# A change to a kernel

A Trainium2 kernel in raw Bass. Each change is traced through the code before it is run; then its result is given, and at the end why.

## The inputs

From the reference program:

~~~python
D_MODEL = 1024
BATCH = 1
SEQ = 256
DEPTH = 2
GRID_W = 64
CTX_LEN = 256
N_MIXERS = 4
ALPHA = (2 * DEPTH) ** 0.25
BETA = (8 * DEPTH) ** -0.25
LN_EPS = 1e-5
SHORT_CONV = 3
MOD_CHUNKS = 6
HY_ORDER = 2
HY_BANDS = 8
HY_EMB = 1 + 2 * HY_BANDS
HY_FILTER_W = 64
HY_TARGET = 1e-2
HY_FAST = 0.3
HY_SLOW = 1.5
RW_HEAD = 64
RW_HEADS = D_MODEL // RW_HEAD
RW_DECAY_LORA = 64
RW_AAA_LORA = 64
RW_GATE_LORA = 160
RW_GN_EPS = 64e-5
SSD_INNER = 2 * D_MODEL
SSD_HEAD = 64
SSD_HEADS = SSD_INNER // SSD_HEAD
SSD_STATE = 128
SSD_GROUPS = 4
SSD_CHUNK = 64
GDN_HEAD = 128
GDN_QK_HEADS = D_MODEL // GDN_HEAD
GDN_V_HEADS = 2 * GDN_QK_HEADS
GDN_CHUNK = 64
FFN_DENSE = 2816
N_EXPERTS = 8
TOP_K = 2
FFN_EXPERT = 3584
F32 = jnp.float32
kernel_name = 'hybrid_hyena_rwkv7_ssd_gdn_moe_trunk'
~~~

The reference program's inputs, by name, type and shape:

~~~text
x: float32 [1, 256, 1024]
c: float32 [1, 1024]
ctx: float32 [1, 256, 1024]
c_ctx: float32 [1024]
mod_w: float32 [2, 1024, 6144]
mod_b: float32 [2, 6144]
ln_g: float32 [2, 2, 1024]
ln_b: float32 [2, 2, 1024]
hy_w_in: float32 [1024, 3072]
hy_b_in: float32 [3072]
hy_conv_w: float32 [3, 3072]
hy_conv_b: float32 [3072]
hy_f_w1: float32 [17, 64]
hy_f_b1: float32 [64]
hy_f_w2: float32 [64, 64]
hy_f_b2: float32 [64]
hy_f_freq: float32 [2, 64]
hy_f_w3: float32 [64, 4096]
hy_decay: float32 [4, 1024]
hy_skip: float32 [2, 1024]
hy_w_out: float32 [1024, 1024]
hy_b_out: float32 [1024]
rw_mu: float32 [6, 1024]
rw_w_rkv: float32 [3, 1024, 1024]
rw_w0: float32 [2, 1024]
rw_w1: float32 [2, 1024, 64]
rw_w2: float32 [2, 64, 1024]
rw_a0: float32 [2, 1024]
rw_a1: float32 [2, 1024, 64]
rw_a2: float32 [2, 64, 1024]
rw_g1: float32 [1024, 160]
rw_g2: float32 [160, 1024]
rw_k_k: float32 [1024]
rw_k_a: float32 [1024]
rw_r_k: float32 [16, 64]
rw_lnx_g: float32 [1024]
rw_lnx_b: float32 [1024]
rw_w_out: float32 [1024, 1024]
ssd_w_in: float32 [1024, 5184]
ssd_conv_w: float32 [3, 3072]
ssd_conv_b: float32 [3072]
ssd_dt_bias: float32 [2, 32]
ssd_A_log: float32 [2, 32]
ssd_d_skip: float32 [32]
ssd_norm_g: float32 [2048]
ssd_w_out: float32 [2048, 1024]
gdn_w_in: float32 [1024, 6208]
gdn_conv_w: float32 [3, 4096]
gdn_dt_bias: float32 [2, 16]
gdn_A_log: float32 [2, 16]
gdn_norm_g: float32 [128]
gdn_w_out: float32 [2048, 1024]
ffn_w13: float32 [1, 1024, 5632]
ffn_w2: float32 [1, 2816, 1024]
moe_router: float32 [1, 1024, 8]
moe_w13: float32 [1, 8, 1024, 7168]
moe_w2: float32 [1, 8, 3584, 1024]
~~~

## The kernel

This version passes the check below. Parts that the changes do not touch are left out, as marked.

~~~python
from contextlib import ExitStack
import math
import numpy as np
import concourse.bass as bass
from concourse import mybir
F32 = mybir.dt.float32
F32R = mybir.dt.float32r
I32 = mybir.dt.int32
U32 = mybir.dt.uint32
ALU = mybir.AluOpType
ACT = mybir.ActivationFunctionType
AXX = mybir.AxisListType.X
P = 128
D = 1024
KT = D // P
SEQ = 256
T = 2 * SEQ
# ... lines 18 to 60 left out
def constants():
    f64 = np.float64
    i = np.arange(P)
    ident = np.eye(P)
    mean = np.full((P, P), 1.0 / D)
    same_head = (i[:, None] // HN == i[None, :] // HN).astype(f64)
    common = np.concatenate([ident, mean, same_head, same_head / HN, np.ones((P, P)),
# ... lines 68 to 154 left out
    last = EC - 1
# ... lines 156 to 168 left out
    return dict(expert_products=pe, expert_copies=act, expert_vectors=dve)
# ... lines 170 to 178 left out
        self.eng, self.sem, self.n = eng, sem, 0
# ... lines 180 to 226 left out
def build(nc, a, out, consts):
    ctx = ExitStack()
    with ctx, nc.allow_non_contiguous_dma(reason="a few short columns"):
        sems = {}
        def sem(name):
            if name not in sems:
                sems[name] = ctx.enter_context(nc.semaphore(name))
            return sems[name]
        arena = ctx.enter_context(nc.sbuf_tensor("arena", [P, ARENA], F32))
        bank = [ctx.enter_context(nc.psum_tensor(f"bank{i}", [P, 512], F32)) for i in range(8)]
# ... lines 237 to 257 left out
        before, slot_no = common[:, 5 * P + N_EXP:6 * P + N_EXP], common[:, 6 * P + N_EXP:]
        ident, meanm, heads1, heads64, ones = (common[:, P * j:P * (j + 1)] for j in range(5))
# ... lines 260 to 267 left out
        XT = sb(KT, T)
# ... lines 269 to 307 left out
        SQ = sb(KT, T)
# ... lines 309 to 368 left out
        last = mark()
# ... lines 370 to 378 left out
        XTOK = sb(2, D)
# ... lines 380 to 383 left out
        most = sb(1)
        passes = sb(1).bitcast(I32)
# ... lines 386 to 390 left out
        diag = XT[:, :, 0:P]
# ... lines 392 to 408 left out
        pickT = split("pick_turned", mark() + 2 * D, 2, P)
# ... lines 410 to 414 left out
        slot_share = sb(8)
# ... lines 416 to 450 left out
        def settle(eng):
            eng.sem_inc(sem("settled"), 1)
# ... lines 453 to 465 left out
        def skip_to(eng, steps, name, item, done=None):
# ... lines 467 to 469 left out
            eng.sem_inc(sem(steps), names.index(name) - first)
# ... lines 471 to 475 left out
        def _(sp):
# ... lines 477 to 548 left out
            with sp.Fori(0, n_passes) as p:
# ... lines 550 to 563 left out
                sp.wait_ge(sem("routed"), 2)
                sp.reg_load(n_passes, passes[0:1, 0:1])
# ... lines 566 to 570 left out
        def _(pe):
# ... lines 572 to 577 left out
            for j, n in enumerate(ROW_FILL):
                last = pe.transpose(bank[0][:, j * P:j * P + n], rows[0:n, j, :], ident[0:n, 0:n])
# ... lines 580 to 595 left out
            def mod_turn(layer):
                pe.wait_ge(sem("mod_taken"), 6 * (layer + 1))
                picked = ident.rearrange("p (g r) -> p g r", r=32)[:, :, 0:2]
# ... lines 599 to 606 left out
            for n in range(2):
# ... lines 608 to 632 left out
                for o in range(8):
                    c, f, half = o // 4, o // 2 % 2, o % 2
                    if o >= 4:
                        pe.wait_ge(sem("spectrum_taken"), 8 * n + o - 3)
                    for tt in range(2):
                        last = pe.matmul(bank[o % 4][:, :], fwd[:, tt, c * SEQ + f * P:c * SEQ + (f + 1) * P],
                                         kcs[:, c, tt, half * 512:half * 512 + 512], start=(tt == 0), stop=(tt == 1))
                    last.then_inc(sem("spectrum_full"), 1)
                if n == 0:
                    pe.wait_ge(sem("window"), 8)
                    for k in range(KT):
                        if k >= 2:
                            pe.wait_ge(sem("x_taken"), k - 1)
                        for t in range(NB):
                            last = pe.transpose(bank[4 + k % 2][:, t * P:(t + 1) * P], xin[:, t, k * P:(k + 1) * P], ident)
                        last.then_inc(sem("x_turned"), 1)
            mod_turn(0)
# ... lines 650 to 661 stand in the diff
                pe.wait_ge(sem("conv_done"), m + 1)
                if m >= 2:
                    pe.wait_ge(sem("v_taken"), m - 1)
                for t in range(NB):
                    last = pe.transpose(bank[4 + m % 2][:, t * P:(t + 1) * P], cv[m % 2][:, t * P:(t + 1) * P], ident)
                last.then_inc(sem("v_turned"), 1)
            for m in range(24):
                if m % 2 == 0:
                    s = rg.loaded_slot()
                if m >= 4:
                    pe.wait_ge(sem("proj_taken"), m - 3)
                w = ring[s].rearrange("p (k n) -> p k n", n=256)[:, :, (m % 2) * P:(m % 2 + 1) * P]
                for k in range(KT):
                    last = pe.matmul(bank[m % 4][:, :], w[:, k, :], UT[:, k, :], start=(k == 0), stop=(k == KT - 1))
                last.then_inc(sem("proj_full"), 1)
                if 1 <= m <= KT:
                    turn_v(m - 1)
# ... lines 679 to 708 left out
            def turn_z(g):
                half, s = g // 2, g % 2
                pe.wait_ge(sem("long_taken"), 4 * (g + 2))
                for tt in range(2):
                    for ct in range(4):
                        last = pe.transpose(bank[6 + tt][:, ct * P:(ct + 1) * P],
                                            X1[:, 4 * half + ct, s * SEQ + tt * P:s * SEQ + tt * P + P], ident)
# ... lines 716 to 734 left out
            pe.matmul(bank[ln_banks(1)[0]][:, :], meanm, SQ[:, 4, :], start=True, stop=False)
            pe.wait_ge(sem("residual_done"), 8)
            pe.matmul(bank[ln_banks(1)[0]][:, :], meanm, XT[:, KT - 1, :], start=False, stop=True)\
                .then_inc(sem("ln_mean"), 1)
            ln_var(1)
            def hidden(f):
# ... lines 741 to 743 left out
                pe.wait_ge(sem("hidden_taken"), f + 1)
# ... lines 745 to 756 left out
            pe.wait_ge(sem("hidden_taken"), FT + 2)
# ... lines 758 to 773 left out
            for j in range(3):
                pe.wait_ge(sem("mean_sum"), 6 + j + 1)
                pe.matmul(b, meanm, SQ[:, 4 + j, :], start=(j == 0), stop=False)
            for k in (6, 7):
                pe.wait_ge(sem("residual_done"), 8 + k + 1)
                last = pe.matmul(b, meanm, XT[:, k, :], start=False, stop=(k == 7))
            last.then_inc(sem("ln_mean"), 1)
            ln_var(2)
            pe.sem_inc(sem("pair_products"), len(STEPS["pair_products"]))
            pe.sem_inc(sem("ahead_products"), len(STEPS["ahead_products"]))
# ... lines 784 to 792 left out
            def lora_gate():
                pe.wait_ge(sem("xm_ready"), 4 * KT)
                for r0, r1 in ((0, P), (P, GATE_LORA)):
                    b = bank[2 + r0 // P]
                    for k in range(KT):
                        last = pe.matmul(b[0:r1 - r0, 0:SEQ], lg1[:, k, r0:r1], XM[:, k, 0:SEQ], start=(k == 0),
                                         stop=(k == KT - 1))
                last.then_inc(sem("lora_full"), 1)
            pe.wait_ge(sem("ld_table1"), 32)
            mm = pe.matmul
            def turn(b, src):
                for t in range(NB):
                    last = pe.transpose(bank[b][:, t * P:(t + 1) * P], src[:, t * P:(t + 1) * P], ident)
# ... lines 806 to 1049 left out
                    ahead_queries(i + 1, range(0, 4))
                else:
                    out_products(16, 19)
                step(pe, "pair_copies", "out_copy", i)
                mm(bank[4][:, 0:SEQ], heads64, YF, start=True, stop=True)\
                    .then_inc(sem("pair_products"), one("pair_products", "mean_sum"))
                if more:
                    ahead_queries(i + 1, range(4, KT))
                else:
                    out_products(19, 23)
                step(pe, "pair_copies", "square", i)
                mm(bank[5][:, 0:SEQ], heads64, YS, start=True, stop=True)\
                    .then_inc(sem("pair_products"), one("pair_products", "var_sum"))
                if more:
                    ahead_gate(i + 1)
                else:
                    out_products(23, OUT_TILES)
# ... lines 1067 to 1076 stand in the diff
                ahead_values(0, [k])
            pe.wait_ge(sem("xm_ready"), 6 * KT)
            ahead_queries(0, range(KT))
            pe.wait_ge(sem("lora_taken"), 4)
            ahead_gate(0)
            for i in range(KT - 1):
                pair(i, True)
            pair(KT - 1, False)
            pe.wait_ge(sem("pair_done"), 2)
            pe.sem_inc(sem("expert_products"), len(STEPS["expert_products"]))
            def mean3(n):
                pe.wait_ge(sem("residual_done"), 16 + n + 1)
                return pe.matmul(bank[ln_banks(3)[0]][:, 0:SEQ], meanm, XT[:, OUT_ORDER[n], seg[1]], start=(n == 0),
                                 stop=(n == KT - 1))
            for n, m in enumerate(OUT_ORDER):
                if n >= 4:
                    mean3(n - 4)
# ... lines 1094 to 1098 left out
            for k in range(KT):
                pe.wait_ge(sem("ln_square"), 16 + k + 1)
                last = pe.matmul(bank[ln_banks(3)[1]][:, 0:SEQ], meanm, SQ[:, k, 0:SEQ], start=(k == 0), stop=(k == KT - 1))
            last.then_inc(sem("ln_var"), 1)
            pe.wait_ge(sem("diag_ready"), 1)
            for half in range(2):
                last = pe.matmul(bank[half][:, :], ones, diag[:, 4 * half:4 * half + 4, :], start=True, stop=True)
            last.then_inc(sem("row_full"), 1)
            pe.wait_ge(sem("ld_router"), 16)
            for k in range(KT):
                pe.wait_ge(sem("u_ready"), 3 + k)
                last = pe.matmul(bank[4][0:N_EXP, 0:SEQ], rt_w[:, k, :], UT[:, k, seg[1]], start=(k == 0), stop=(k == KT - 1))
            last.then_inc(sem("logits_full"), 1)
            for tt in range(2):
                for k in range(KT):
                    last = pe.transpose(bank[(6, 7, 2, 3)[2 * tt + k // 4]][:, (k % 4) * P:(k % 4) * P + P],
                                        UT[:, k, SEQ + tt * P:SEQ + tt * P + P], ident)
                if tt == 0:
                    last.then_inc(sem("tok_full"), 1)
                    pe.wait_ge(sem("logits_turned"), 1)
                    for t in range(2):
                        turned = pe.transpose(bank[5][:, t * N_EXP:(t + 1) * N_EXP], logit_t[0:N_EXP, t * P:(t + 1) * P],
# ... lines 1121 to 1126 stand in the diff
            pe.matmul(places[:, 8:16], ones, chosen[:, 0, :], start=True, stop=False)
            pe.matmul(places[:, 8:16], before, chosen[:, 1, :], start=False, stop=True)
            pe.matmul(places[:, 16:24], ones, chosen[:, 0, :], start=True, stop=False)
            pe.matmul(places[:, 16:24], ones, chosen[:, 1, :], start=False, stop=True).then_inc(sem("places_full"), 1)
            def gather(b0):
                for k in range(KT):
                    for tt in range(2):
                        last = pe.matmul(bank[b0 + k // 4][:, (k % 4) * P:(k % 4) * P + P],
                                         UTOK[:, tt, k * P:(k + 1) * P], pick[:, tt, :], start=(tt == 0), stop=(tt == 1))
                return last
            def hidden_products(kind, c, item):
                b0 = 0 if kind == "gate" else 2
                for n in range(PIECES):
                    step(pe, "expert_vectors", f"low_{kind}{c}_{n}", item)
                    s = LOADS.index((kind, c, n // 2)) % ERN
                    wh, wl = high_piece(kind, n), piece(kind, low[s], n // 2, n % 2)
                    for kk in range(2):
# ... lines 1144 to 1149 left out
                    last.then_inc(sem("expert_products"), 1)
            def turn_hidden(c, item):
                step(pe, "expert_vectors", f"h{c}", item)
                for f in range(EF):
                    last = pe.transpose(bank[6 + f // 4][:, (f % 4) * P:(f % 4) * P + P], HTOK[:, f * P:f * P + P], ident)
                spare = bank[7][:, 3 * P:4 * P]
                if c < 2:
                    last = pe.transpose(spare, pick[:, c, :], ident)
# ... lines 1158 to 1161 left out
                last.then_inc(sem("expert_products"), 1)
            def down_products(c, item):
                step(pe, "expert_vectors", f"hidden_low{c}", item)
                for n in range(PIECES):
                    step(pe, "expert_vectors", f"low_down{c}_{n}", item)
                    half, i_ = n // 2, n % 2
                    s = LOADS.index(("down", c, half)) % ERN
                    wh, wl = high_piece("down", n), piece("down", low[s], half, i_)
                    for f in range(4 * i_, EF if i_ else 4):
                        for x, w_ in ((HTH, wh), (HTH, wl), (HTL, wh)):
                            last = pe.matmul(bank[4 + half][:, :], x[:, f, :], w_[:, f - 4 * i_, :],
                                             start=(c == 0 and f == 0 and x is HTH and w_ is wh),
                                             stop=(c == EC - 1 and f == EF - 1 and x is HTL))
                    last.then_inc(sem("expert_products"), 1)
            def spread(item):
                step(pe, "expert_vectors", "yg_low", item)
                for o in range(4):
                    tt, half = divmod(o, 2)
# ... lines 1180 to 1195 stand in the diff
            with pe.Fori(0, n_passes) as p:
                with pe.Fori(0, N_EXP) as e:
                    item = p * N_EXP + e
                    for c in range(EC):
                        if c == 0:
                            step(pe, "expert_vectors", "xg_low", item)
                        else:
                            step(pe, "expert_copies", f"silu{c - 1}", item)
                        hidden_products("gate", c, item)
                        if c == 0:
                            spread(item)
                            step(pe, "expert_vectors", f"h{EC - 1}", item - 1)
                        else:
                            if c == 1:
                                step(pe, "expert_vectors", "added3", item)
                            turn_hidden(c - 1, item)
                        hidden_products("up", c, item)
# ... lines 1213 to 1218 left out
                    gather(0).then_inc(sem("expert_products"), 1)
# ... lines 1220 to 1223 left out
        def _(act):
# ... lines 1225 to 1247 left out
            def take_mod(layer, ch):
                act.wait_ge(sem("mod_full"), 24 * layer + 4 * ch + 4)
                act.copy(mod_rows[layer][:, ch, :], bank[6 + ch % 2][:, 0:256]).then_inc(sem("mod_taken"), 1)
            for n in range(2):
# ... lines 1252 to 1262 left out
                for o in range(8):
                    act.wait_ge(sem("spectrum_full"), 8 * n + o + 1)
                    c, f, half = o // 4, o // 2 % 2, o % 2
                    act.copy(KSP[:, 4 * n + 2 * c + f, half * 512:half * 512 + 512], bank[o % 4][:, :])\
                        .then_inc(sem("spectrum_taken"), 1)
                if n == 0:
                    for k in range(KT):
                        act.wait_ge(pe_x, k + 1)
                        act.copy(XT[:, k, :], bank[4 + k % 2][:, :]).then_inc(sem("x_taken"), 1)
            def ready_log():
                act.activation(eps[:, 4:5], eps[:, 0:1], ACT.Ln)
            def ln_squares(n):
                for j in range(4):
                    act.wait_ge(sem("ln_centred"), 8 * (n - 1) + 2 * j + 2)
                    act.activation(SQ[:, 2 * j:2 * j + 2, :], XT[:, 2 * j:2 * j + 2, :], ACT.Square)\
                        .then_inc(sem("ln_square"), 2)
# ... lines 1279 to 1284 left out
            for m in range(24):
# ... lines 1286 to 1290 left out
                if 1 <= m <= KT:
                    act.wait_ge(sem("v_turned"), m)
                    act.copy(ZT[:, :, (m - 1) * P:m * P], bank[4 + (m - 1) % 2][:, :].rearrange("p (t c) -> p t c", t=NB))\
# ... lines 1294 to 1296 left out
            for g in range(4):
                half, s = g // 2, g % 2
                for tt in range(2):
                    act.wait_ge(sem("z_turned"), 2 * g + tt + 1)
                    act.copy(ZT[:, 2 * s + tt, half * 512:half * 512 + 512], bank[6 + tt][:, :]).then_inc(sem("z_taken"), 1)
            rw = Ring(act, w_loaded)
            rw.n = ffn_start
            def upper(f):
                s = rw.loaded_slot()
                act.wait_ge(up_loaded[s], rw.it16 + 16 * ((rw.n - 1 - ffn_start) // RN + 1))
                if not isinstance(f, int) or f >= 2:
                    act.wait_ge(sem("hidden_taken"), f + 1)
                act.copy(WH[s % 2], ring[s].rearrange("p (c n) -> p c n", n=P)).then_inc(sem("ffn_high"), 1)
# ... lines 1310 to 1315 left out
            for j in range(4):
                act.wait_ge(sem("ln_scaled"), 2 * j + 2)
                for k in (2 * j, 2 * j + 1):
                    for s in range(2):
                        last = act.activation(UH[k // 4][:, k % 4, seg[s]], XT[:, k, seg[s]], ACT.Identity,
                                              bias=per_stream(fold_shift[0], k, s), scale=per_stream(fold_scale[0], k, s))
                last.then_inc(sem("u_high"), 1)
            def silu(f, j):
                act.wait_ge(sem("hidden_full"), f + 1)
                act.wait_ge(sem("sil_free"), f + 1)
# ... lines 1326 to 1328 left out
            for c in range(FT // 2):
                s = rw.loaded_slot()
                act.wait_ge(sem("hidden_full"), FT + c - 1)
                act.copy(WH[s % 2], ring[s].rearrange("p (c n) -> p c n", n=P)).then_inc(sem("ffn_high"), 1)
                act.wait_ge(sem("hidden_mult"), 2 * c + 2)
                act.copy(HH[c % 2], H[:, 2 * c:2 * c + 2, :]).then_inc(sem("ffn_high"), 1)
# ... lines 1335 to 1344 left out
            for j in range(4):
                act.wait_ge(sem("ln_scaled"), 8 + 2 * j + 2)
                for k in (2 * j, 2 * j + 1):
                    for s in range(2):
                        last = act.activation(UP[:, k, s, 1:SEQ + 1], XT[:, k, seg[s]], ACT.Identity,
# ... lines 1350 to 1361 left out
            act.copy(HA, bank[1][:, :]).then_inc(sem("lora_taken"), 1)
# ... lines 1363 to 1366 left out
            def lora_gate():
                act.wait_ge(sem("lora_full"), 3)
                act.activation(G1a, bank[2][:, 0:SEQ], ACT.Sigmoid).then_inc(sem("lora_taken"), 1)
                act.activation(G1b[0:32, :], bank[3][0:32, 0:SEQ], ACT.Sigmoid).then_inc(sem("lora_taken"), 1)
            def ahead_keys(j):
                step(act, "ahead_products", "keys", j)
                act.copy(Kf, bank[4][:, :]).then_inc(sem("ahead_copies"), one("ahead_copies", "key_copy"))
# ... lines 1374 to 1398 left out
            def ahead_values(j):
                step(act, "ahead_products", "values", j)
                act.copy(Vf, bank[6][:, :]).then_inc(sem("ahead_copies"), one("ahead_copies", "value_copy"))
            def ahead_queries(j):
                step(act, "ahead_products", "queries", j)
                act.copy(Rf, bank[7][:, 0:SEQ]).then_inc(sem("ahead_copies"), one("ahead_copies", "query_copy"))
            def ahead_gate(j):
                step(act, "ahead_products", "gate", j)
                act.copy(Gn, bank[6][:, 0:SEQ]).then_inc(sem("ahead_copies"), one("ahead_copies", "gate"))
            def pair(i, more):
                def first_copy(lv, h):
                    step(act, "pair_products", f"first_{lv}_{h}", i)
                    act.copy(YP[h].rearrange("p x c -> p (x c)"), bank[h][:, :])\
                        .then_inc(sem("pair_copies"), one("pair_copies", f"first_copy_{lv}_{h}"))
                def z_copy(h):
                    step(act, "pair_products", f"z_{h}", i)
                    act.copy(Q[:, 2 * h:2 * h + 2, :, C:P].rearrange("p d b c -> p (d b) c"),
                             bank[6 + h][:, :].rearrange("p (x c) -> p x c", c=C))\
                        .then_inc(sem("pair_copies"), one("pair_copies", f"z_copy_{h}"))
                for h in range(2):
                    step(act, "pair_vectors", f"joined_0_{h}", i)
                    act.copy(AB[h].rearrange("p x c -> p (x c)"), bank[h][:, :])\
                        .then_inc(sem("pair_copies"), one("pair_copies", f"score_copy_{h}"))
                for d in range(2):
                    step(act, "pair_products", f"a_turned_{d}", i)
                    act.copy(Q[:, d::2, :, 0:C], bank[6 + d][:, :].rearrange("p (b h c) -> p h b c", h=2, c=C))\
# ... lines 1425 to 1427 left out
                for d in range(2):
                    step(act, "pair_products", f"b_turned_{d}", i)
                    act.copy(Btok[d], b4(4 + d)).then_inc(sem("pair_copies"), one("pair_copies", f"b_copy_{d}"))
                first_copy(1, 0)
                step(act, "pair_products", "k_turned_0", i)
                act.copy(Ktok[0], b4(6)).then_inc(sem("pair_copies"), one("pair_copies", "k_copy_0"))
                first_copy(1, 1)
                step(act, "pair_products", "k_turned_1", i)
                act.copy(Ktok[1], b4(7)).then_inc(sem("pair_copies"), one("pair_copies", "k_copy_1"))
                step(act, "pair_products", "v_turned", i)
                act.copy(Vt, b4(5)).then_inc(sem("pair_copies"), one("pair_copies", "v_copy"))
# ... lines 1439 to 1450 left out
                for h in range(2):
                    for d in range(2):
                        step(act, "pair_products", f"wu_{h}{d}", i)
                        act.copy(Q[:, 2 * h + d, :, :], b4(h if d == 0 else 2 + h))\
# ... lines 1455 to 1460 left out
                for s_ in range(2):
                    last = act.copy(YF.rearrange("p (x c) -> p x c", c=C)[:, s_::2, :],
                                    bank[2 + s_][:, 0:2 * C].rearrange("p (x c) -> p x c", c=C))
                last.then_inc(sem("pair_copies"), one("pair_copies", "out_copy"))
                step(act, "pair_vectors", "centred", i)
                act.activation(YS, YN, ACT.Square).then_inc(sem("pair_copies"), one("pair_copies", "square"))
                if more:
                    ahead_queries(i + 1)
                step(act, "pair_products", "var_sum", i)
                act.activation(YS, bank[5][:, 0:SEQ], ACT.Ln, bias=eps[:, 1:2])\
                    .then_inc(sem("pair_copies"), one("pair_copies", "log_var"))
                step(act, "pair_copies", "log_var", i)
                act.activation(YS, YS, ACT.Exp, scale=-0.5).then_inc(sem("pair_copies"), one("pair_copies", "norm"))
                if more:
                    step(act, "pair_pool", "gate_copy", i)
                    ahead_gate(i + 1)
            act.sem_inc(sem("pair_copies"), len(STEPS["pair_copies"]))
            act.sem_inc(sem("ahead_copies"), len(STEPS["ahead_copies"]))
# ... lines 1479 to 1486 stand in the diff
            ahead_queries(0)
            ahead_gate(0)
            for i in range(KT - 1):
                pair(i, True)
            pair(KT - 1, False)
            ready_log()
            squares3 = SQ[:, :, 0:SEQ]
            for j in range(4):
                act.wait_ge(sem("ln_centred"), 16 + 2 * j + 2)
                act.activation(squares3[:, 2 * j:2 * j + 2, :], XT[:, 2 * j:2 * j + 2, seg[1]], ACT.Square)\
                    .then_inc(sem("ln_square"), 2)
            for name, row in (("ln_g", rowg), ("ln_b", rowb)):
                load("ld_last_rows", row, a[name][1, 1:2, :].partition_broadcast(P))
            ln_root(3, SEQ)
            act.wait_ge(sem("row_full"), 1)
            for half in range(2):
                act.copy(rowG[:, half * 512:half * 512 + 512], bank[half][:, :]).then_inc(sem("row_taken"), 1)
            for k in range(KT):
                act.wait_ge(sem("ln_scaled"), 16 + k + 1)
                act.activation(UT[:, k, seg[1]], XT[:, k, seg[1]], ACT.Identity, bias=mod_b[:, k:k + 1],
                               scale=mod_g[:, k:k + 1]).then_inc(sem("u_ready"), 1)
            for tt in range(2):
                act.wait_ge(sem("tok_full"), tt + 1)
                for h in range(2):
                    act.copy(UTOK[:, tt, h * 512:h * 512 + 512], bank[(6, 7, 2, 3)[2 * tt + h]][:, :])\
# ... lines 1512 to 1522 stand in the diff
                return last
            def hidden_high(c, item):
                step(act, "expert_products", f"turned{c}", item)
                if c < 2:
                    act.copy(pickT[:, c, :], bank[7][:, 3 * P:4 * P])
                for g, n in enumerate((4, EF - 4)):
                    last = act.copy(HTH[:, 4 * g:4 * g + n, :].rearrange("p a b -> p (a b)"), bank[6 + g][:, 0:n * P])
                last.then_inc(sem("expert_copies"), 1)
            def high_digits(kind, c, item, ns=range(PIECES)):
                for n in ns:
                    q = LOADS.index((kind, c, n // 2))
                    if n % 2 == 0:
                        act.wait_ge(sem(f"ew_loaded{q % ERN}"), 16 * len(LOADS) // ERN * item + 16 * (q // ERN + 1))
                    kind0, c0, half0 = LOADS[q - PIECES // 2]
                    step(act, "expert_products", f"{kind0}{c0}_{2 * half0 + n % 2}", item - (1 if q < PIECES // 2 else 0))
                    act.copy(high_piece(kind, n), piece(kind, ering[q % ERN], n // 2, n % 2))\
                        .then_inc(sem("expert_copies"), 1)
            def yield_high(item):
                step(act, "expert_products", f"down{EC - 1}_{PIECES - 1}", item - 1)
                for half in range(2):
                    last = act.activation(YGH[:, half, :], bank[4 + half][:, :], ACT.Copy, scale=slot_share[:, 0:1])
                last.then_inc(sem("expert_copies"), 1)
            act.sem_inc(sem("expert_copies"), len(STEPS["expert_copies"]))
            act.wait_ge(sem("routed"), 2)
            n_passes = act.value_load(passes[0:1, 0:1], min_val=1, max_val=2)
# ... lines 1548 to 1573 left out
            for tt in range(2):
                act.wait_ge(sem("fin_centred"), tt + 1)
                act.activation(XTOK[:, tt, :], OUT[:, tt, :], ACT.Square, accum_out=stat[:, tt, 1:2])\
# ... lines 1577 to 1581 left out
        def _(pool):
# ... lines 1583 to 1594 left out
            for k in range(KT):
                for s in range(2):
                    pool.tensor_scalar(XT[:, k, seg[s]], XT[:, k, seg[s]], float(ALPHA), per_stream(gate_bias, k, s),
# ... lines 1598 to 1610 left out
            for m in range(1, KT - 1):
# ... lines 1612 to 1614 left out
                pool.tensor_tensor(SQ[:, 4, :], XT[:, 0, :] if m == 1 else SQ[:, 4, :], XT[:, m, :], ALU.add)\
                    .then_inc(sem("mean_sum"), 1)
            for k in range(KT):
                pool.wait_ge(sem("u_low"), k // 2 + 1)
                pool.tensor_scalar(XT[:, k, :], XT[:, k, :], kept_scale[0][:, k:k + 1], kept_shift[0][:, k:k + 1],
                                   ALU.mult, ALU.add).then_inc(sem("x_scaled2"), 1)
            for j in range(3):
                pool.wait_ge(sem("residual_done"), 8 + 2 * j + 2)
                pool.tensor_tensor(SQ[:, 4 + j, :], XT[:, 2 * j, :], XT[:, 2 * j + 1, :], ALU.add)\
# ... lines 1624 to 1659 left out
            pool.sem_inc(sem("pair_finish"), len(STEPS["pair_finish"]))
            pool.sem_inc(sem("pair_pool"), len(STEPS["pair_pool"]) - 2)
            pool.sem_inc(sem("ahead_pool"), len(STEPS["ahead_pool"]))
# ... lines 1663 to 1672 left out
            for k in range(KT):
                pool.tensor_scalar(XT[:, k, seg[1]], XT[:, k, seg[1]], kept_scale[1][:, k:k + 1], kept_shift[1][:, k:k + 1],
                                   ALU.mult, ALU.add).then_inc(sem("x_scaled"), 1)
            pool.tensor_tensor(diag, ident.unsqueeze(1).to_broadcast([P, KT, P]),
                               modv[1][:, 5 * KT:6 * KT, 0:1].to_broadcast([P, KT, P]), ALU.mult)\
                .then_inc(sem("diag_ready"), 1)
            for k in range(KT):
                pool.wait_ge(sem("u_ready"), 3 + k)
                pool.tensor_scalar(XT[:, k, seg[1]], XT[:, k, seg[1]], col("ln_g", 2 * KT + k), col("ln_b", 2 * KT + k),
                                   ALU.mult, ALU.add).then_inc(sem("y_ready"), 1)
        @block.vector
        def _(dve):
# ... lines 1685 to 1691 left out
            magic = float(1.5 * 2 ** 23)
# ... lines 1693 to 1711 left out
            for n in range(2):
                for q in range(4):
# ... lines 1714 to 1729 left out
                    dve.sem_inc(sem("taps"), 1)
                    dve.sem_inc(sem("filter_taken"), 1)
# ... lines 1732 to 1746 left out
            def modulate(layer, first, streams=(0, 1)):
                for k in range(KT):
                    for s in streams:
                        last = dve.tensor_scalar(UT[:, k, seg[s]], XT[:, k, seg[s]], mv(layer, first + 1, k, s),
# ... lines 1751 to 1753 left out
            def fold(n, layer, first):
# ... lines 1755 to 1759 left out
                dve.tensor_scalar(kept_scale[n - 1], ln_row("ln_g", n), float(ALPHA), None, ALU.mult)
                dve.tensor_scalar(kept_shift[n - 1], ln_row("ln_b", n), float(ALPHA), None, ALU.mult)
                link(dve.tensor_tensor(fold_shift[n - 1], scale, b, ALU.mult))
                link(dve.tensor_tensor(fold_shift[n - 1], fold_shift[n - 1], shift, ALU.add))
            def residual(n, layer, gate, b0, banks):
                dve.wait_ge(sem(f"x_scaled{n}"), 16 if n == 1 else 8)
                for m in range(KT):
                    dve.wait_ge(sem("out_full"), 8 * (n - 1) + m + 1)
                    for s in range(2):
                        last = dve.scalar_tensor_tensor(out=XT[:, m, seg[s]], in0=bank[b0 + m % banks][:, seg[s]],
                                                        scalar=mv(layer, gate, m, s), in1=XT[:, m, seg[s]],
                                                        op0=ALU.mult, op1=ALU.add)
                    last.then_inc(sem("residual_done"), 1)
            def centre(n):
                dve.wait_ge(sem("ln_mean"), n)
                dve.wait_ge(sem("residual_done"), 8 * n)
                for j in range(4):
# ... lines 1777 to 1785 stand in the diff
                x = XT[:, 2 * j:2 * j + 2, :]
                dve.tensor_tensor(x, x, rstd.unsqueeze(1).to_broadcast([P, 2, T]), ALU.mult).then_inc(sem("ln_scaled"), 2)
            dve.wait_ge(sem("spectrum_full"), 16)
            modulate(0, 0)
            tile, first, n = ROWS["hy_b_out"]
            out_bias = vec[:, tile * P + first:tile * P + first + n]
            dve.tensor_tensor(gate_bias, modv[0][:, 2 * KT:3 * KT, :], out_bias.unsqueeze(2).to_broadcast([P, KT, 2]),
                              ALU.mult).then_inc(sem("folded"), 1)
            fold(1, 0, 3)
            tile, first, n = ROWS["rw_mu"]
            mu = vec[:, tile * P + first:tile * P + first + n]
            dve.tensor_scalar(mu_half, mu, 0.5, None, ALU.mult)
            dve.tensor_scalar(mu_rest, mu, -1.0, 1.0, ALU.mult, ALU.add)
            for p_ in pad:
                link(dve.memset(p_[:, :, 0:1], 0.0))
                link(dve.memset(p_[:, :, SEQ + 1:SEQ + 2], 0.0))
# ... lines 1802 to 1816 left out
            def products(g):
                n, half = g // 4, g // 2 % 2
                cs = slice(half * 512, half * 512 + 512)
                for f in range(2):
# ... lines 1821 to 1828 left out
                    dve.sem_inc(sem("bins_mult"), 1)
# ... lines 1830 to 1833 left out
                    dve.sem_inc(sem("bins_mult"), 1)
                    dve.sem_inc(sem("bins_taken"), 1)
# ... lines 1836 to 1841 left out
            def gating(g):
                n, half, s = g // 4, g // 2 % 2, g % 2
                X = [X1, X2][n]
                for ct in range(4):
                    dve.wait_ge(sem("long_full"), 4 * g + ct + 1)
                    x = X[:, 4 * half + ct, seg[s]].rearrange("p (t e) -> p e t", e=2)
                    dve.tensor_tensor(x, x, bank[4 + ct][:, 0:SEQ].rearrange("p (e t) -> p e t", e=2), ALU.mult)\
                        .then_inc(sem("long_taken"), 1)
            for g in range(8):
                products(g)
                real_sums(g)
                if g >= 1:
                    gating(g - 1)
            gating(7)
            residual(1, 0, 2, 0, 4)
            def lower(f, j):
                s = (ffn_start + j) % RN
                dve.wait_ge(sem("ffn_high"), f + 1)
# ... lines 1860 to 1865 stand in the diff
                dve.wait_ge(sem("ln_scaled"), 2 * j + 2)
                for k in (2 * j, 2 * j + 1):
                    for s in range(2):
                        last = dve.tensor_scalar(UT[:, k, seg[s]], XT[:, k, seg[s]], per_stream(fold_scale[0], k, s),
                                                 per_stream(fold_shift[0], k, s), ALU.mult, ALU.add)
                last.then_inc(sem("u_whole"), 1)
            def u_low(j):
                dve.wait_ge(sem("u_high"), j + 1)
                dve.wait_ge(sem("u_whole"), j + 1)
                g, c = j // 2, 2 * (j % 2)
                dve.tensor_tensor(UL[g][:, c:c + 2, :], UT[:, 2 * j:2 * j + 2, :], UH[g][:, c:c + 2, :].bitcast(F32),
                                  ALU.subtract).then_inc(sem("u_low"), 1)
            dve.wait_ge(sem("ln_rstd"), 1)
            scale_pair(0)
            scale_pair(1)
            turn_on(0)
            scale_pair(2)
            turn_on(1)
            u_low(0)
            scale_pair(3)
            turn_on(2)
            u_low(1)
# ... lines 1888 to 1895 stand in the diff
                                  bank[2 * ((ffn_start + j) % 2) + 1][:, :], ALU.mult).then_inc(sem("hidden_mult"), 1)
                dve.wait_ge(sem("hidden_mult"), f + 1)
                dve.sem_inc(sem("hidden_taken"), 1)
                dve.sem_inc(sem("sil_free"), 1)
            with_loop(dve, FT - 1, lambda f, j: (lower(f + 1, j + 1), hid(f, j)))
            hid(FT - 1, FT - 1)
            for c in range(FT // 2):
                s = (ffn_start + FT + c) % RN
                dve.wait_ge(sem("ffn_high"), FT + 2 * c + 1)
                dve.tensor_tensor(WL[s], ring[s].rearrange("p (c n) -> p c n", n=P), WH[s % 2].bitcast(F32),
                                  ALU.subtract).then_inc(sem("ffn_low"), 1)
                dve.wait_ge(sem("ffn_high"), FT + 2 * c + 2)
                dve.tensor_tensor(HL[c], H[:, 2 * c:2 * c + 2, :], HH[c % 2].bitcast(F32), ALU.subtract)\
                    .then_inc(sem("ffn_low"), 1)
            residual(2, 0, 5, 0, 8)
            link(dve.memset(UP[:, :, :, 0:1], 0.0))
            link(dve.memset(UP[:, :, :, SEQ + 1:SEQ + 2], 0.0))
# ... lines 1913 to 1946 left out
            dve.sem_inc(sem("pair_done"), 1)
# ... lines 1948 to 2099 left out
            dve.sem_inc(sem("pair_vectors"), len(STEPS["pair_vectors"]))
            dve.sem_inc(sem("ahead_vectors"), len(STEPS["ahead_vectors"]))
# ... lines 2102 to 2116 left out
            dve.sem_inc(sem("pair_done"), 1)
# ... lines 2118 to 2129 left out
            for n, m in enumerate(OUT_ORDER):
                dve.wait_ge(sem("out_full"), 16 + n + 1)
                dve.scalar_tensor_tensor(out=XT[:, m, seg[1]], in0=out_sum(m), scalar=mv(1, 2, m, 1), in1=XT[:, m, seg[1]],
# ... lines 2133 to 2135 left out
            for j in range(4):
                x = XT[:, 2 * j:2 * j + 2, seg[1]]
# ... lines 2138 to 2141 left out
            for j in range(4):
                x = XT[:, 2 * j:2 * j + 2, seg[1]]
                dve.tensor_tensor(x, x, rstd[:, 0:SEQ].unsqueeze(1).to_broadcast([P, 2, SEQ]), ALU.mult)\
                    .then_inc(sem("ln_scaled"), 2)
            dve.wait_ge(sem("logits_full"), 1)
            dve.tensor_copy(logit_t[0:N_EXP, :], bank[4][0:N_EXP, 0:SEQ]).then_inc(sem("logits_turned"), 1)
            dve.wait_ge(sem("logits_full"), 2)
            link(dve.tensor_copy(logit, bank[5][:, 0:16].rearrange("p (t e) -> p t e", t=2)))
            for tt in range(2):
                last = dve.max(mx[:, tt, :], logit[:, tt, :])
            link(last)
            for tt in range(2):
                last = dve.max_index(ix.rearrange("p (t e) -> p t e", t=2)[:, tt, :], mx[:, tt, :], logit[:, tt, :])
            link(last)
            link(dve.tensor_copy(ixf.rearrange("p t e -> p (t e)"), ix))
            for tt in range(2):
                last = dve.tensor_scalar(hot[:, tt, :], expert_no, ixf[:, tt, 0:1], None, ALU.is_equal)
            link(last)
            for tt in range(2):
                last = dve.scalar_tensor_tensor(out=chosen[:, tt, :], in0=expert_no, scalar=ixf[:, tt, 1:2],
                                                in1=hot[:, tt, :], op0=ALU.is_equal, op1=ALU.add)
# ... lines 2163 to 2168 stand in the diff
            for q in range(2):
                last = dve.tensor_scalar(slots[:, :, q * N_EXP:(q + 1) * N_EXP], place, 1.0 + q * P, None, ALU.subtract)
            link(last)
            def choose(item):
                for tt in range(2):
                    last = dve.tensor_scalar(pick[:, tt, :], slot_no, slots[:, tt, bass.ds(item, 1)], None, ALU.is_equal)
                return last
            def gathered_low():
                for g in range(2):
                    last = dve.tensor_tensor(XGL[:, 4 * g:4 * g + 4, :].rearrange("p a b -> p (a b)"), bank[g][:, :],
                                             XGH[:, 4 * g:4 * g + 4, :].bitcast(F32).rearrange("p a b -> p (a b)"),
                                             ALU.subtract)
                return last
            def low_digits(kind, c, item, ns=range(PIECES)):
                for n in ns:
                    s = LOADS.index((kind, c, n // 2)) % ERN
                    step(dve, "expert_copies", f"high_{kind}{c}_{n}", item)
# ... lines 2186 to 2188 left out
            def yield_low(item):
                step(dve, "expert_copies", "yg_high", item)
                for half in range(2):
                    last = dve.scalar_tensor_tensor(out=YGL[:, half, :], in0=bank[4 + half][:, :], scalar=slot_share[:, 0:1],
# ... lines 2193 to 2197 left out
                    step(dve, "expert_products", f"spread{o}", item)
                    sums = OUT[:, tt, half * 512:half * 512 + 512]
                    dve.tensor_tensor(sums, sums, bank[4 + o][:, :], ALU.add).then_inc(sem("expert_vectors"), 1)
            def hidden(c, item):
                step(dve, "expert_products", f"up{c}_{PIECES - 1}", item)
                step(dve, "expert_copies", f"silu{c}", item)
                for v in range(2):
                    last = dve.tensor_tensor(HTOK[:, v * EH:v * EH + EH], sil2[:, v * EH:v * EH + EH],
                                             bank[2 + v][:, 0:EH], ALU.mult)
                last.then_inc(sem("expert_vectors"), 1)
            def hidden_low(c, item):
                step(dve, "expert_copies", f"hidden_high{c}", item)
                for g, n in enumerate((4, EF - 4)):
                    last = dve.tensor_tensor(HTL[:, 4 * g:4 * g + n, :].rearrange("p a b -> p (a b)"),
                                             bank[6 + g][:, 0:n * P],
                                             HTH[:, 4 * g:4 * g + n, :].bitcast(F32).rearrange("p a b -> p (a b)"),
# ... lines 2214 to 2222 stand in the diff
            link(dve.tensor_tensor(w12[:, :, 3:4], w12[:, :, 2:3], w12[:, :, 1:2], ALU.mult))
            for tt in range(2):
                dve.tensor_scalar(comb[:, tt, :], expert_no, ixf[:, tt, 0:1], w12[:, tt, 2:3], ALU.is_equal, ALU.mult)
                last = dve.tensor_scalar(hot[:, tt, :], expert_no, ixf[:, tt, 1:2], w12[:, tt, 3:4], ALU.is_equal, ALU.mult)
            link(last)
            link(dve.tensor_tensor(comb, comb, hot, ALU.add))
# ... lines 2229 to 2235 stand in the diff
            with dve.Fori(0, n_passes) as p:
                with dve.Fori(0, N_EXP) as e:
                    item = p * N_EXP + e
                    for c in range(EC):
                        low_digits("gate", c, item, [0])
                        if c == 0:
                            step(dve, "expert_copies", "xg_high", item)
                            gathered_low().then_inc(sem("expert_vectors"), 1)
                        low_digits("gate", c, item, range(1, PIECES))
                        if c == 0:
                            yield_low(item)
                        if c == 1:
                            hidden(0, item)
                        low_digits("up", c, item)
                        if c == 0:
                            add_spread(item)
                        else:
                            hidden_low(c - 1, item)
                            if c == EC - 1:
                                step(dve, "expert_products", f"turned{c - 1}", item)
                                dve.tensor_copy(slot_share[:, 0:1], bank[7][:, bass.ds(3 * P + item, 1)])
# ... lines 2257 to 2268 left out
            for tt in range(2):
                o = OUT[:, tt, :]
                link(dve.tensor_tensor(o, o, rowG, ALU.mult))
                link(dve.scalar_tensor_tensor(out=o, in0=XTOK[:, tt, :], scalar=float(ALPHA), in1=o, op0=ALU.mult,
                                              op1=ALU.add))
                link(dve.tensor_reduce(stat[:, tt, 0:1], o, AXX, ALU.add))
# ... lines 2275 to 2304 left out
~~~

## The check

Each version is built for the chip and then run in the instruction-level simulator with its race detector on. The run must end, and the outputs must be finite and agree with the reference within bounds. A version can fail by a data race, a semaphore race, a deadlock, NaN or inf, wrong values, a read of memory that it has not written, or a refusal by the build. The simulator fills memory that was never written with NaN and refuses most reads of bytes that still belong to an earlier tile.

## Change 1, to the kernel above

~~~diff
--- before.py
+++ after.py
@@ -650,12 +650,12 @@
             pe.wait_ge(sem("spectrum_taken"), 16)
             def ln_var(n):
                 b = bank[ln_banks(n)[1]][:, :]
-                for k in range(4):
+                for k in range(2):
                     pe.wait_ge(sem("ln_square"), 8 * (n - 1) + k + 1)
                     pe.matmul(b, meanm, SQ[:, k, :], start=(k == 0), stop=False)
-                for j in range(2):
-                    pe.wait_ge(sem("square_pair"), 2 * (n - 1) + j + 1)
-                    last = pe.matmul(b, meanm, SQ[:, 4 + 2 * j, :], start=False, stop=(j == 1))
+                for j in range(1, 4):
+                    pe.wait_ge(sem("square_pair"), 3 * (n - 1) + j)
+                    last = pe.matmul(b, meanm, SQ[:, 2 * j, :], start=False, stop=(j == 3))
                 last.then_inc(sem("ln_var"), 1)
             pe.wait_ge(sem("u_ready"), 2)
             def turn_v(m):
@@ -1067,10 +1067,10 @@
             for k in range(KT):
                 pe.wait_ge(sem("xm_ready"), 2 * KT + k + 1)
                 ahead_keys(0, [k])
+            lora_gate()
             pe.wait_ge(sem("lora_taken"), 2)
             ahead_decay(0)
             ahead_rate(0)
-            lora_gate()
             ahead_key_sum(0)
             for k in range(KT):
                 pe.wait_ge(sem("xm_ready"), 4 * KT + k + 1)
@@ -1121,6 +1121,14 @@
                                               ident[0:N_EXP, 0:N_EXP])
                     turned.then_inc(sem("logits_full"), 1)
             last.then_inc(sem("tok_full"), 1)
+            def turn_y(tt, banks):
+                for k in range(KT):
+                    last = pe.transpose(bank[banks[k // 4]][:, (k % 4) * P:(k % 4) * P + P],
+                                        XT[:, k, SEQ + tt * P:SEQ + tt * P + P], ident)
+                last.then_inc(sem("tok_full"), 1)
+            pe.wait_ge(sem("row_taken"), 2)
+            pe.wait_ge(sem("y_ready"), KT)
+            turn_y(0, (0, 1))
             pe.wait_ge(sem("routed"), 1)
             places = bank[5][:, 16:40]
             pe.matmul(places[:, 0:8], before, chosen[:, 0, :], start=True, stop=True)
@@ -1180,16 +1188,11 @@
                     pe.matmul(bank[4 + o][:, :], pickT[:, tt, :], YGH[:, half, :], start=True, stop=False)
                     pe.matmul(bank[4 + o][:, :], pickT[:, tt, :], YGL[:, half, :], start=False, stop=True)\
                         .then_inc(sem("expert_products"), 1)
-            pe.wait_ge(sem("tok_taken"), 4)
-            pe.wait_ge(sem("row_taken"), 2)
+            pe.wait_ge(sem("tok_taken"), 2)
+            turn_y(1, (6, 7))
+            pe.wait_ge(sem("tok_taken"), 6)
             pe.wait_ge(sem("first_expert"), 1)
             gather(0).then_inc(sem("first_expert"), 1)
-            pe.wait_ge(sem("y_ready"), KT)
-            for tt in range(2):
-                for k in range(KT):
-                    last = pe.transpose(bank[(6, 7, 2, 3)[2 * tt + k // 4]][:, (k % 4) * P:(k % 4) * P + P],
-                                        XT[:, k, SEQ + tt * P:SEQ + tt * P + P], ident)
-            last.then_inc(sem("tok_full"), 1)
             pe.wait_ge(sem("routed"), 2)
             n_passes = pe.value_load(passes[0:1, 0:1], min_val=1, max_val=2)
             pe.wait_ge(sem("tok_taken"), 8)
@@ -1479,8 +1482,8 @@
             ahead_keys(0)
             for k in range(KT):
                 kept(XR, 0, k, 1)
+            lora_gate()
             ahead_rates(0)
-            lora_gate()
             ahead_key_log(0)
             ahead_exps(0)
             ahead_values(0)
@@ -1512,11 +1515,10 @@
                         .then_inc(sem("tok_taken"), 1)
             act.wait_ge(sem("gap"), 1)
             act.activation(w12[:, :, 1:2], w12[:, :, 0:1], ACT.Exp).then_inc(sem("gap_exp"), 1)
-            act.wait_ge(sem("tok_full"), 3)
             for tt in range(2):
+                act.wait_ge(sem("tok_full"), 3 + tt)
                 for h in range(2):
-                    act.copy(XTOK[:, tt, h * 512:h * 512 + 512], bank[(6, 7, 2, 3)[2 * tt + h]][:, :])\
-                        .then_inc(sem("tok_taken"), 1)
+                    act.copy(XTOK[:, tt, h * 512:h * 512 + 512], bank[6 * tt + h][:, :]).then_inc(sem("tok_taken"), 1)
             def copy_gathered():
                 for g in range(2):
                     last = act.copy(XGH[:, 4 * g:4 * g + 4, :].rearrange("p a b -> p (a b)"), bank[g][:, :])
@@ -1777,9 +1779,9 @@
                     x = XT[:, 2 * j:2 * j + 2, :]
                     dve.tensor_tensor(x, x, bank[ln_banks(n)[0]][:, :].unsqueeze(1).to_broadcast([P, 2, T]), ALU.subtract)\
                         .then_inc(sem("ln_centred"), 2)
-                for j in range(2):
-                    dve.wait_ge(sem("ln_square"), 8 * (n - 1) + 4 + 2 * j + 2)
-                    dve.tensor_tensor(SQ[:, 4 + 2 * j, :], SQ[:, 4 + 2 * j, :], SQ[:, 5 + 2 * j, :], ALU.add)\
+                for j in range(1, 4):
+                    dve.wait_ge(sem("ln_square"), 8 * (n - 1) + 2 * j + 2)
+                    dve.tensor_tensor(SQ[:, 2 * j, :], SQ[:, 2 * j, :], SQ[:, 2 * j + 1, :], ALU.add)\
                         .then_inc(sem("square_pair"), 1)
                 dve.wait_ge(sem("ln_centred"), 8 * n)
             def scale_pair(j):
@@ -1860,6 +1862,8 @@
                 dve.tensor_tensor(WL[s], ring[s].rearrange("p (c n) -> p c n", n=P), WH[s % 2].bitcast(F32),
                                   ALU.subtract).then_inc(sem("ffn_low"), 1)
             lower(0, 0)
+            dve.sem_inc(sem("hidden_taken"), 2)
+            dve.sem_inc(sem("sil_free"), 2)
             centre(1)
             fold(2, 1, 0)
             def turn_on(j):
@@ -1888,8 +1892,6 @@
             turn_on(3)
             u_low(2)
             u_low(3)
-            dve.sem_inc(sem("hidden_taken"), 2)
-            dve.sem_inc(sem("sil_free"), 2)
             def hid(f, j):
                 dve.wait_ge(sem("sil_ready"), f + 1)
                 dve.tensor_tensor(Hf[:, bass.ds(f * T, T)], sil[j % 2],
@@ -2163,6 +2165,8 @@
             link(last)
             dve.sem_inc(sem("routed"), 1)
             dve.tensor_tensor(w12[:, :, 0:1], mx[:, :, 1:2], mx[:, :, 0:1], ALU.subtract).then_inc(sem("gap"), 1)
+            dve.memset(slot_share, 0.0)
+            dve.memset(pickT.bitcast(F32), 0.0)
             dve.wait_ge(sem("places_full"), 1)
             link(dve.scalar_tensor_tensor(out=place, in0=bank[5][:, 16:32].rearrange("p (t e) -> p t e", t=2), scalar=1.0,
                                           in1=chosen, op0=ALU.add, op1=ALU.mult))
@@ -2214,9 +2218,8 @@
                                              ALU.subtract)
                 last.then_inc(sem("expert_vectors"), 1)
             choose(0).then_inc(sem("first_expert"), 1)
-            dve.memset(slot_share, 0.0)
-            dve.memset(pickT.bitcast(F32), 0.0)
             link(dve.tensor_reduce(most, bank[5][:, 32:40], AXX, ALU.max))
+            dve.tensor_scalar(passes, most, float(P), 1.0, ALU.is_gt, ALU.add).then_inc(sem("routed"), 1)
             dve.wait_ge(sem("gap_exp"), 1)
             link(dve.tensor_scalar(w12[:, :, 0:1], w12[:, :, 1:2], 1.0, None, ALU.add))
             link(dve.reciprocal(w12[:, :, 2:3], w12[:, :, 0:1]))
@@ -2229,7 +2232,6 @@
             for q in range(2):
                 last = dve.tensor_copy(shares[:, :, q * N_EXP:(q + 1) * N_EXP], comb)
             link(last)
-            dve.tensor_scalar(passes, most, float(P), 1.0, ALU.is_gt, ALU.add).then_inc(sem("routed"), 1)
             dve.sem_inc(sem("expert_vectors"), len(STEPS["expert_vectors"]))
             dve.wait_ge(sem("routed"), 2)
             n_passes = dve.value_load(passes[0:1, 0:1], min_val=1, max_val=2)
~~~

### Trace

1. Hunks in order.
 - PE `ln_var`: rows 0 and 1 of SQ go straight in; sums of (2,3), (4,5), (6,7) come through `square_pair`, now 3 per norm.
 - PE: `lora_gate()` (banks 2, 3, XM, `lora_full`) moves ahead of the `lora_taken` 2 wait, `ahead_decay`, `ahead_rate`.
 - PE: `turn_y(0, (0, 1))` is added before the `routed` 1 wait, under `row_taken` 2 and `y_ready` KT.
 - PE: `turn_y(1, (6, 7))` after `tok_taken` 2; `gather(0)` after `tok_taken` 6; the old transposes of XT go.
 - ACT: `lora_gate()` before `ahead_rates(0)`.
 - ACT: XTOK copies wait `tok_full` 3 then 4, banks `6 * tt + h`.
 - DVE `centre`: three pair additions.
 - DVE: credits of 2 on `hidden_taken` and `sil_free` move before `centre(1)`.
 - DVE: memsets of slot_share and pickT move before the `places_full` wait.
 - DVE: `passes` and its `routed` increment move up, before `gap_exp`.

2. Squares. ACT adds 2 to `ln_square` per pair. For n=1, DVE j=1 waits 4 (rows 2, 3 written), j=2 waits 6, j=3 waits 8. PE waits `ln_square` 1 and 2 for rows 0 and 1, then `square_pair` 1, 2, 3 for rows 2, 4, 6. All eight rows enter once; start is k=0 and stop is j=3. For n=2, DVE waits 12, 14, 16 and PE waits 4, 5, 6. Could PE read row 2 before the sum? It no longer reads rows 2 or 3 directly, so no. The third norm uses `ln_square` 16+k+1 with no pairs, and `ln_var` is called with 1 and 2 only in the printed lines. Counts agree.

3. Does this form a wait cycle? DVE has issued all four subtractions before the first pair wait, ACT's squares need only `ln_centred`, and PE needs both. No cycle. The row sums that Pool keeps in SQ rows 4 to 6 feed the mean, which is finished before `ln_centred`, so the squares do not overwrite live sums.

4. Credits. Old place: after `u_low(3)`; new place: after `lower(0, 0)`. PE `hidden(f)` waits `hidden_taken` f+1, so f=0 and f=1 pass earlier. Did the credit stand for the readiness of UL? `u_low(3)` was followed directly by `dve.sem_inc` with no link or wait. The Trainium skill's PSUM page says a sequencer instruction waits only for dispatch of earlier ones, so the old credit could not order UL; a separate wait on `u_low` must exist in lines 741-756, which are left out. The old version passes with the race detector on, which makes that inference firm for the last pair at least.

5. Banks behind the credit. `hid` reads bank `2 * (j % 2) + 1`, so the hidden products use banks 0 to 3. `residual(1, 0, 2, 0, 4)` reads the same banks, but PE has waited `residual_done` 8 before the last mean matmul, ahead of `hidden`. If the norm's banks overlap 0 to 3, the u tiles depend on `ln_scaled`, hence on rstd and on centring, before any product that uses them. ACT `silu` also needs `hidden_full`, so the early `sil_free` cannot let it write before PE finishes a group. ACT `upper` has no credit wait for f=0, f=1 needs 2, and f=2 needs 3, which still needs one `hid`. Nothing breaks in the visible lines.

6. LoRA gate. PE now waits `xm_ready` 32 after `ahead_keys` needed up to 24, then adds to `lora_full`; ACT waits 3 after `kept(XR, 0, k, 1)`, in the same relative order. Could ACT's G1a write and PE wait on each other? PE's gate needs no `lora_taken`; ACT's first two takes, HA among them, precede `ahead_keys` on ACT. `pe.wait_ge(sem("lora_taken"), 2)` then passes from ACT's queue order. Whether DVE makes mix 3 after something that needs decay or rate, and which banks those two use, is in omitted lines. Printed ahead banks are 4, 6, 7; gate products use 2 and 3, and HA came from bank 1. No printed conflict.

7. `turn_y(0)`. It writes banks 0 and 1, whose row matmuls ACT copied to rowG: `row_taken` 2 closes it. It reads XT seg 1 after Pool's eight `y_ready`, each of which waits `u_ready` 3+k, so ACT's read of XT is over before Pool overwrites it. Pool waits for nothing from `places`, so waiting before `routed` cannot cycle. `tok_full` becomes 3.

8. `turn_y(1)`. Banks 6 and 7 held UTOK tt=0; ACT's first two copies give `tok_taken` 2, exactly the wait. `tok_full` becomes 4. ACT's sequence of takes is 2 (banks 6, 7), 4 (2, 3), 6 (0, 1), 8 (6, 7). `gather(0)` writes banks 0 and 1 and reads UTOK; 6 covers both. The kept wait for 8 covers 6 and 7 before the loop. ACT waits `gap` first, which DVE issues before `places_full`, so there is no cycle.

9. Early `routed` 2. SP, PE and ACT can read `passes` sooner; `most` is linked before it. Does anyone need `shares` through `routed`? PE's first loop step waits on `expert_vectors` `xg_low`, which needs DVE's `sem_inc` of `len(STEPS["expert_vectors"])`, still after `link(last)` of `shares`. ACT reads slot_share in `yield_high`, and writes pickT, after `routed` 2; both memsets now stand before the linked `place` operation on DVE. That is closed.

10. Early memsets. pickT sits at `mark() + 2 * D`, an overlay. DVE has seen `logits_full` 2, so the router products and the logits transposes are complete. Newly concurrent PE reads are UT (second half), XT, `ident`, `before`, `ones`, `chosen`. XT and SQ are allocated before `last = mark()`; UT's address is in omitted lines. No printed line puts pickT over any of these. XTOK, an ordinary `sb(2, D)`, is written earlier too, with only the small routing tiles newly live beside it. SP's loop concerns slots whose waits are left out.

11. Legality: memset, fp32 transposes to PSUM and in-place SBUF adds use forms already in the kernel; PSUM outputs stay within a 2 KiB bank.

12. Weighing: no count fails and no printed bank is shared without a wait. The riskiest new access is `turn_y(1, (6, 7))`, closed by `pe.wait_ge(sem("tok_taken"), 2)`. What remains is a possible race on overlays or LoRA banks that the printed lines do not show. The forecast is a pass.

Verdict before the run: it passes the check (chance of passing: 77 in 100).

### Result

The version passed the check.

## Why change 1 passed

A near version failed with a data race:

~~~text
RaceCondition: Single-core race (core 0)
READ(arena) without proper synchronization with prior op WRITE(arena) which is DVE instruction #1115, but this READ is only synchronized with DVE instructions through #1114.
Prior Instruction I-15380 : DVE Memset out=[dt.float32@arena_set+47464:[[53000, 128], [1, 8]]] mode=Const constant=0 
Current Instruction I-12264 : ACT Activation wait:S[expert_products]>=R[Activation_tmp_12259] out=[dt.float32r@yg_high_90_set:[[1024, 128], [1, 512]]] in=[dt.float32@bank4_set:[[512, 128], [1, 512]], 0, dt.float32@arena_set+47464:[[53000, 128], [1, 1]], 0] func=ActivationFunctionType.Copy 
~~~

From that version to this one:

~~~diff
--- before.py
+++ after.py
@@ -2166,4 +2166,6 @@
             dve.sem_inc(sem("routed"), 1)
             dve.tensor_tensor(w12[:, :, 0:1], mx[:, :, 1:2], mx[:, :, 0:1], ALU.subtract).then_inc(sem("gap"), 1)
+            dve.memset(slot_share, 0.0)
+            dve.memset(pickT.bitcast(F32), 0.0)
             dve.wait_ge(sem("places_full"), 1)
             link(dve.scalar_tensor_tensor(out=place, in0=bank[5][:, 16:32].rearrange("p (t e) -> p t e", t=2), scalar=1.0,
@@ -2219,6 +2221,4 @@
             link(dve.tensor_reduce(most, bank[5][:, 32:40], AXX, ALU.max))
             dve.tensor_scalar(passes, most, float(P), 1.0, ALU.is_gt, ALU.add).then_inc(sem("routed"), 1)
-            dve.memset(slot_share, 0.0)
-            dve.memset(pickT.bitcast(F32), 0.0)
             dve.wait_ge(sem("gap_exp"), 1)
             link(dve.tensor_scalar(w12[:, :, 0:1], w12[:, :, 1:2], 1.0, None, ALU.add))
~~~

The place that could most easily have broken is the earlier `routed` increment. `passes` now adds it before the `gap_exp` wait, and ACT starts its expert work after `act.wait_ge(sem("routed"), 2)`.

ACT's first `yield_high` then reads `scale=slot_share[:, 0:1]`. The `step` on `expert_products` at `item - 1` gives no order after DVE's memset; `routed` orders the zeroing before that read.

Here `dve.memset(slot_share, 0.0)` stands before the `places_full` wait, ahead of the `passes` instruction that carries the increment. The linked `place` operation lies between.

The near version had both memsets after that increment. Its message names the pair: the DVE Memset I-15380, eight elements wide, is instruction #1115, and the ACT Activation I-12264, a Copy scaled from the same arena address, is ordered only through #1114. Before the change the memsets also stood ahead of `passes`, which protected them.

The rule, from code and message: a write that another engine relies on must precede the increment that engine waits for. The message names only slot_share. PE's first use of pickT, in `spread`, first waits on the `yg_low` step, which DVE supplies after both memsets.

On a chip. No chip run of this version is shown, and a pass in the simulator leaves that open.

The trace in hindsight. The forecast was right. Step 9 decided it: ACT reads slot_share after `routed` 2, and "both memsets now stand before the linked `place` operation". The near version's message confirms that what counts is the slot_share memset standing before the increment on `passes`. No step's conclusion is false, though step 5 quotes the bank that `hid` reads without `ffn_start`; the code has `2 * ((ffn_start + j) % 2) + 1`, which still keeps to banks 0 to 3. Step 12 named `turn_y(1, (6, 7))` as the riskiest access, and its wait of `tok_taken` 2 does close it. Steps 4 (the UL wait), 5 (norm and hidden banks), 6 (decay and rate banks) and 10 (the address of pickT) rested on left-out lines or inference. The pass settles those doubts for the simulator only.

To carry over. When a semaphore increment on a compute instruction moves earlier, list every compute write that stood before it in the old order and that a waiting engine uses, and check that each still precedes it or is covered by another wait of that engine, initial memsets included.
